# A change to a kernel

A Trainium2 kernel in Tile. Each change is traced through the code before it is run; then its result is given, and at the end why.

## The inputs

From the reference program:

~~~python
D_MODEL = 1024
BATCH = 1
SEQ = 2048
DEPTH = 1
N_META = 16
BLOCK = 128
WINDOW = 128
HEAD_DIM = 64
ATT_Q_HEADS = D_MODEL // HEAD_DIM
ATT_KV_HEADS = max(ATT_Q_HEADS // 8, 1)
ATT_GROUP = ATT_Q_HEADS // ATT_KV_HEADS
ATT_WIDTH = ATT_Q_HEADS * HEAD_DIM
ATT_KV_WIDTH = ATT_KV_HEADS * HEAD_DIM
ROPE_THETA = 10000.0
RWKV_HEAD = 64
RWKV_HEADS = D_MODEL // RWKV_HEAD
RWKV_WIDTH = RWKV_HEADS * RWKV_HEAD
DECAY_LORA = 64
ICLR_LORA = 64
RWKV_SHIFT_WIDTH = 3 * RWKV_WIDTH + DECAY_LORA + ICLR_LORA
RMS_EPS = 1e-6
GN_EPS = 64e-5
NEG_INF = -1e30
SPLIT_SIZES = (ATT_WIDTH, ATT_KV_WIDTH, ATT_KV_WIDTH, ATT_WIDTH, RWKV_WIDTH, RWKV_WIDTH, RWKV_WIDTH, DECAY_LORA, ICLR_LORA, RWKV_WIDTH, D_MODEL, D_MODEL)
IN_WIDTH = 2 * ATT_WIDTH + 2 * ATT_KV_WIDTH + 4 * RWKV_WIDTH + DECAY_LORA + ICLR_LORA + 2 * D_MODEL
kernel_name = 'hybrid_swa_sink_rwkv7_gated_merge'
_drawn_inputs = setup_inputs
def setup_inputs(seed: int = 0) -> dict:
    key = jax.random.key(seed)
    ks = jax.random.split(key, 20)
    f32 = jnp.float32
    def nrm(k, shape, s):
        return jax.random.normal(k, shape, f32) * s
    L = DEPTH
    return {
        'x': nrm(ks[0], (BATCH, SEQ, D_MODEL), 1.0),
        'meta_tokens': nrm(ks[1], (N_META, D_MODEL), 1.0),
        'norm_w': 1.0 + nrm(ks[2], (L, D_MODEL), 0.05),
        'w_in': nrm(ks[3], (L, D_MODEL, IN_WIDTH), D_MODEL ** -0.5),
        'att_sinks': nrm(ks[4], (L, ATT_Q_HEADS), 1.0),
        'rk_mu': jax.random.uniform(ks[5], (L, RWKV_SHIFT_WIDTH), f32, 0.0, 1.0),
        'rk_w0': jax.random.uniform(ks[6], (L, RWKV_WIDTH), f32, -6.0, -1.0),
        'rk_w2': nrm(ks[7], (L, DECAY_LORA, RWKV_WIDTH), 0.1),
        'rk_a0': nrm(ks[8], (L, RWKV_WIDTH), 0.5),
        'rk_a2': nrm(ks[9], (L, ICLR_LORA, RWKV_WIDTH), 0.5 * ICLR_LORA ** -0.5),
        'rk_k_k': 0.85 + nrm(ks[10], (L, RWKV_WIDTH), 0.05),
        'rk_k_a': 1.0 + nrm(ks[11], (L, RWKV_WIDTH), 0.05),
        'rk_r_k': nrm(ks[12], (L, RWKV_HEADS, RWKV_HEAD), 0.1),
        'rk_ln_w': 1.0 + nrm(ks[13], (L, RWKV_WIDTH), 0.05),
        'rk_ln_b': nrm(ks[14], (L, RWKV_WIDTH), 0.01),
        'w_branch_att': nrm(ks[15], (L, ATT_WIDTH, D_MODEL), ATT_WIDTH ** -0.5),
        'w_branch_rwkv': nrm(ks[16], (L, RWKV_WIDTH, D_MODEL), RWKV_WIDTH ** -0.5),
        'w_out': nrm(ks[17], (L, D_MODEL, D_MODEL), D_MODEL ** -0.5),
        'final_norm_w': 1.0 + nrm(ks[18], (D_MODEL,), 0.05),
    }
def setup_inputs(seed=0):
    import zlib
    import numpy as np
    out = dict(_drawn_inputs(seed))
    spreads = {}
    factors = {'att_sinks': 37.835,
     'rk_w2': 4.74,
     'rk_k_k': 10.205,
     'rk_k_a': 3.175,
     'rk_ln_w': 3.577,
     'rk_ln_b': 27.452}
    for name, (base, spread) in spreads.items():
        noise = np.random.default_rng([zlib.crc32(name.encode()), seed]).standard_normal(out[name].shape)
        drawn = base * np.exp(spread * noise) if base else spread * noise
        out[name] = __import__('jax').numpy.asarray(drawn.astype(out[name].dtype))
    for name, factor in factors.items():
        out[name] = (out[name] * factor).astype(out[name].dtype)
    return out
~~~

## The kernel

This version passes the check below. Parts that the changes do not touch are left out, as marked.

~~~python
import math
from contextlib import ExitStack
import numpy as np
import concourse.bass as bass
import concourse.tile as tile
from concourse import mybir
from concourse._compat import with_exitstack
F32 = mybir.dt.float32
F32R = mybir.dt.float32r
F16 = mybir.dt.float16
BF16 = mybir.dt.bfloat16
I32 = mybir.dt.int32
AF = mybir.ActivationFunctionType
ALU = mybir.AluOpType
AX = mybir.AxisListType
PSUM = bass.MemoryType.PSUM
DRAM = bass.MemoryType.DRAM
P = 128
D = 1024
KT = D // P
SEQ = 2048
META = 16
T = SEQ + META
NH = 16
C = 64
CAP = 5 * C
GC = 9
COL = {}
# ... lines 29 to 33 left out
DECAY = math.exp(-0.5)
RSQRT_MAGIC = 1597463007.0
EXPONENT = 0x7F800000
W3 = {"k": "k", "r": "r", "v": "v", "lo": "v"}
PR = {"mu_r": 0, "mu_k": 8, "mu_v": 16, "mu_lo": 24, "w0": 32, "a0": 40, "k_k": 48, "k_a": 56, "r_k": 64,
      "ln_w": 72, "ln_b": 80}
NPR = 88
class K:
    def __init__(self, tc, ins, scratch):
        self.tc, self.nc = tc, tc.nc
        self.i = ins
        self.s = scratch
        self.pin = True
    def mm(self, *a, **k):
        r = self.nc.tensor.matmul(*a, **k)
        return self.tc.keep_in_program_order(r) if self.pin else r
    def tr(self, *a):
        r = self.nc.tensor.transpose(*a)
        return self.tc.keep_in_program_order(r) if self.pin else r
    def constants(self, ctx):
        nc, tc, i = self.nc, self.tc, self.i
        c = ctx.enter_context(tc.tile_pool(name="const", bufs=1))
        self.cpool = c
        def ones(shape, name):
            t = c.tile(shape, F32, name=name, tag=name)
            nc.gpsimd.memset(t, 1.0)
            return t
        def keep(t, pattern, base, mult, op, fill=0.0):
            nc.gpsimd.affine_select(out=t, in_=t, pattern=pattern, compare_op=op, fill=fill, base=base,
                                    channel_multiplier=mult)
        self.ident = ones([P, P], "ident")
        keep(self.ident, [[-1, P]], 0, 1, ALU.is_equal)
        self.two = ones([P, 2], "two")
        nc.gpsimd.memset(self.two[0:64, 1:2], 0.0)
        nc.gpsimd.memset(self.two[64:128, 0:1], 0.0)
        self.mA = ones([P, P], "mA")
        for r0 in (0, 64):
            keep(self.mA[r0:r0 + 64, 0:64], [[1, 64]], -1, -1, ALU.is_ge)
            keep(self.mA[r0:r0 + 64, 64:128], [[1, 64]], 0, -1, ALU.is_ge)
        self.one_row = ones([1, P], "one_row")
        self.scan1 = c.tile([P, CAP], BF16, name="scan1", tag="scan1")
        nc.gpsimd.memset(self.scan1, 1.0)
        nc.gpsimd.memset(self.scan1.rearrange("p (c t) -> p c t", t=C)[:, :, 0:1], 0.0)
        self.eps = c.tile([P, 1], F32, name="eps", tag="eps")
        nc.gpsimd.memset(self.eps, 1e-6)
    def params(self):
        nc, tc, i, c = self.nc, self.tc, self.i, self.cpool
        with tc.tile_pool(name="par", bufs=1, side="right") as pool, tc.tile_pool(name="par_ps", bufs=1, space=PSUM, side="right") as pp:
            rows = pool.tile([P, P], F32, name="rows")
# ... lines 83 to 88 left out
            pt = pp.tile([P, P], F32, name="pt")
            self.tr(pt, rows, self.ident)
            self.par = c.tile([P, NPR], F32, name="par", tag="par")
            nc.vector.tensor_copy(self.par, pt[:, :NPR])
        self.mu2 = c.tile([P, 25, 2], F32, name="mu2", tag="mu2")
        nc.vector.tensor_copy(self.mu2[:, :, 0], self.par[:, 0:25])
        nc.vector.tensor_scalar(self.mu2[:, :, 1], self.par[:, 0:25], -1.0, 1.0, op0=ALU.mult, op1=ALU.add)
        self.hp = c.tile([P, 32], F32, name="hp", tag="hp")
# ... lines 97 to 99 left out
    def pcol(self, name, p):
        return self.par[:, PR[name] + p:PR[name] + p + 1]
    def fetch(self, key):
        nc = self.nc
        name, p = key
        c0 = COL[name] + p * P
        if name in W3:
            raw = self.w3pool.tile([P, KT, P], F32, name="wraw", tag="wraw", bufs=2)
        else:
            raw = self.wpool.tile([P, KT, P], F32, name="wraw", tag="wraw", bufs=1)
        nc.sync.dma_start(raw, self.i["w_in"][0, :, c0:c0 + P].rearrange("(k p) c -> p k c", p=P))
        self.wraw[key] = raw, None, None
    def measure(self, key):
# ... lines 113 to 116 left out
        sc = self.wpool.tile([P, 8], F32, name="wsc", tag="wsc", bufs=8)
# ... lines 118 to 121 left out
        row = self.wdr.tile([1, P], F32, name="wm", tag="wm")
        all_ = self.wpool.tile([P, P], F32, name="wall", tag="wall", bufs=2)
# ... lines 124 to 126 left out
    def ready(self, key):
# ... lines 128 to 142 left out
        hi = pool.tile([P, KT, P], F16, name="whi", tag="whi" + tag)
        lo = pool.tile([P, KT, P], F16, name="wlo", tag="wlo" + tag)
# ... lines 145 to 152 left out
    def w_in(self, name, p):
        key = name, p
        if key not in self.wready:
            self.ready(key)
        return self.wready.pop(key)
    def proj(self, out, w, c0, c1):
        hi, lo = w[:2]
        n = 0
        for k in range(KT):
            for a, b in ((hi, self.uh), (hi, self.ul), (lo, self.uh)):
                self.mm(out, lhsT=a[:, k], rhs=b[:, k, c0:c1], start=(n == 0), stop=(n == 3 * KT - 1))
                n += 1
            if k < KT - 1:
                yield c1 - c0
    def u_scale(self, ctx):
        nc, tc, i = self.nc, self.tc, self.i
        pool = ctx.enter_context(tc.tile_pool(name="u", bufs=1))
        self.uh = pool.tile([P, KT, 2 + T], F16, name="uh", tag="uh")
        self.ul = pool.tile([P, KT, 2 + T], F16, name="ul", tag="ul")
        self.ud = pool.tile([P, 1], F32, name="ud", tag="ud")
        self.hd = {n: self.cpool.tile([P, 8], F32, name="hd", tag="hd" + n) for n in ("ga", "gr")}
    def make_u(self):
        nc, tc, i = self.nc, self.tc, self.i
        p1, p2, ps = self.u1, self.u2, self.ups
        nw = p1.tile([P, D], F32, name="nw")
        nc.sync.dma_start(nw, i["norm_w"].to_broadcast((P, D)))
        sc = p1.tile([P, 4], F32, name="usc")
# ... lines 180 to 190 left out
        def turn(x, n, c0):
            for g in range(2):
                pt = ps.tile([P, 4, P], F32, name="pt", tag="pt")
                for k in range(4):
                    kk = 4 * g + k
                    self.tr(pt[:, k, :n], x[:n, kk * P:(kk + 1) * P], self.ident[:n, :n])
                h = self.uh[:, 4 * g:4 * g + 4, c0:c0 + n]
                nc.scalar.activation(h, pt[:, :, :n], AF.Copy, scale=us)
                nc.vector.scalar_tensor_tensor(self.ul[:, 4 * g:4 * g + 4, c0:c0 + n], pt[:, :, :n], us, h, op0=ALU.mult,
                                               op1=ALU.subtract)
        ahead = []
        for src, n, c0 in jobs:
            x = p2.tile([P, D], F32, name="x", tag="x", bufs=6)
            nc.sync.dma_start(x[:n], src)
            sq = p2.tile([P, D], F32, name="sq", tag="sq")
            ss = p2.tile([P, 1], F32, name="ss", tag="ss", bufs=4)
# ... lines 207 to 217 left out
    def mus(self, w, idx, pool):
        t = pool.tile([P, 2], F32, name="mus", tag="mus", bufs=8)
        self.nc.vector.tensor_scalar(t, self.mu2[:, idx, :], w[2], None, op0=ALU.mult)
        return t
    def mix(self, z, pz, n, pad, mu):
        nc = self.nc
        if pad:
            nc.gpsimd.memset(z[:, 0:pad], 0.0)
        nc.scalar.activation(z[:, pad:pad + n], pz[:, 2:2 + n], AF.Identity, scale=mu[:, 1:2])
        nc.vector.scalar_tensor_tensor(z[:, pad:pad + n], pz[:, 1:1 + n], mu[:, 0:1], z[:, pad:pad + n], op0=ALU.mult,
                                       op1=ALU.add)
    def span(self, c, n):
        if c == 0:
            return 0, META + (n - 1) * C, C - META
        return META + (c - 1) * C, META + (c + n - 1) * C, 0
    def first(self, pairs, fills, outer):
# ... lines 234 to 238 left out
        with ExitStack() as ctx:
            self.wpool = ctx.enter_context(tc.tile_pool(name="w", bufs=2))
            self.wdr = ctx.enter_context(tc.tile_pool(name="wd", bufs=4, space=DRAM))
            right = ctx.enter_context(ExitStack())
            self.p3 = right.enter_context(tc.tile_pool(name="r3", bufs=2, side="right"))
            self.w3pool = right.enter_context(tc.tile_pool(name="w3", bufs=1, side="right"))
            lo = self.lo = self.p3.tile([P, (T + C - META)], F32, name="lo", tag="lo", bufs=1)
            with ExitStack() as c2:
                self.u1 = c2.enter_context(tc.tile_pool(name="u1", bufs=1))
                self.u2 = c2.enter_context(tc.tile_pool(name="u2", bufs=2))
                self.ups = c2.enter_context(tc.tile_pool(name="ups", bufs=3, space=PSUM))
                pq = c2.enter_context(tc.tile_pool(name="uq", bufs=3, space=PSUM))
# ... lines 251 to 258 left out
                def project(nm, c, n):
                    if nm not in w:
                        w[nm] = self.w_in(nm, 0)
                    pz = pq.tile([P, 512], F32, name="pz", tag="pz")
# ... lines 263 to 266 left out
                    else:
                        yield from self.proj(pz[:, :n - c], w[nm], 2 + c, 2 + n)
                        t = self.u2.tile([P, 512], F32, name="t", tag="t")
# ... lines 270 to 302 left out
            self.p2 = ctx.enter_context(tc.tile_pool(name="r2", bufs=2))
            self.dr = ctx.enter_context(tc.tile_pool(name="rd", bufs=2, space=DRAM))
            self.pq = ctx.enter_context(tc.tile_pool(name="rq", bufs=2, space=PSUM))
            self.px = ctx.enter_context(tc.tile_pool(name="rx", bufs=1, space=PSUM))
            self.pa = right.enter_context(tc.tile_pool(name="ra", bufs=3, space=PSUM, side="right"))
# ... lines 308 to 319 left out
            for s in range(len(todo) + 1):
# ... lines 321 to 336 left out
                else:
                    p, gi = todo[s]
                    g = {"p": p, "gi": gi, "chunks": groups[gi], "g0": groups[gi][0][0],
                         "gn": sum(n for _, n in groups[gi]), "z": z}
                    nxt = todo[s + 1][0] if gi == n4 - 1 and s + 1 < len(todo) else None
                    tracks.append((self.prepare(g), [1, 1] + [1] * 16, 0.0, 0.45))
                    tracks.append((self.inverse(g), [8] + [1] * 32, 0.45, 1.0))
                    upto = (total - 3) * (s + 1) // len(todo) if s + 1 < len(todo) else total
                    if gi == 0:
                        upto = max(upto, 4 * (queue.index(("gr", p)) + 1))
# ... lines 347 to 361 left out
    def units(self, n):
        for _ in range(n):
            next(self.br)
            yield 768
    def mixed(self, steps, n, proj, nxt, w3, z, soon):
        self.w3next = w3
        a = max(n - 1, (n + 1) // 2)
# ... lines 369 to 395 left out
        at = 0
# ... lines 397 to 406 left out
    def w3(self, p):
        r = {}
        for n, (nm, mun) in enumerate((("k", "mu_k"), ("r", "mu_r"), ("v", "mu_v"))):
            w = self.w_in(nm, p)
            r[nm] = w, self.mus(w, PR[mun] + p, self.wpool)
        return r
    def projections(self, p, grp, w3, z):
        for c, n in grp:
            a, b, pad = self.span(c, n)
            for nm in "krv":
                w, mu = w3[nm]
                pz = self.pq.tile([P, 512], F32, name="pz", tag="pz")
                yield from self.proj(pz[:, :b - a + 2], w, a, b + 2)
                zt = self.p3.tile([P, CAP], F32, name="z" + nm, tag="z" + nm, bufs=3)
                self.mix(zt, pz, b - a, pad, mu)
                z[nm, p, c] = zt
                yield b - a + 2
    def fill_steps(self, tiles):
        nc = self.nc
        for n, (nm, m) in enumerate(tiles):
            w = self.w_in(nm, m)
            d, hd = w[2:]
            for s in range(4):
# ... lines 430 to 433 left out
                pz = self.pq.tile([P, 512], F32, name="pz", tag="pz")
                yield from self.proj(pz, w, c0, c0 + 512)
                t = self.wpool.tile([P, 512], F32, name="ft", tag="ft")
# ... lines 437 to 444 left out
    def prepare(self, g):
        nc, tc, i, p2, px = self.nc, self.tc, self.i, self.p2, self.px
        p, g0, gn, z, lo = g["p"], g["g0"], g["gn"], g["z"], self.lo
        if g["gi"] == 0:
            lw = self.lw = self.p3.tile([P, P], F32, name="lw", tag="lw")
            nc.sync.dma_start(lw[0:64], i["rk_w2"][0, :, p * P:(p + 1) * P])
            nc.sync.dma_start(lw[64:128], i["rk_a2"][0, :, p * P:(p + 1) * P])
            S = self.S[p] = p2.tile([P, P], F32, name="S", tag="S")
            nc.gpsimd.memset(S, 0.0)
        lw = self.lw
        AR = g["AR"] = p2.tile([P, GC, 2, C], F32, name="AR", tag="AR")
        Am = g["Am"] = p2.tile([P, GC, 2, P], F32, name="Am", tag="Am")
        BT = g["BT"] = p2.tile([P, GC, P], F32, name="BT", tag="BT")
        VS = g["VS"] = p2.tile([P, GC, P], F32, name="VS", tag="VS")
        bv = g["bv"] = p2.tile([P, GC * C], F32, name="bv", tag="bv")
        DC = g["DC"] = p2.tile([P, GC], F32, name="DC", tag="DC")
        sq = self.p3.tile([P, GC * C], F32, name="sq", tag="BK", bufs=1)
        off = 0
        blocks = []
        for c, n in g["chunks"]:
            w = n * C
            nc.scalar.activation(sq[:, off:off + w], z["k", p, c][:, :w], AF.Square, scale=self.pcol("k_k", p))
            blocks += [off + min(b, w - P) for b in range(0, w, P)]
            off += w
        parts = [self.part(g, c, n) for c, n in g["chunks"]]
        nb = 2 * len(blocks)
        pa = self.pa.tile([P, 512], F32, name="pa", tag="aux")
        for j, b in enumerate(blocks):
            for r in (0, 64):
                self.mm(pa[r:r + 64, 2 * j:2 * j + 2], lhsT=sq[:, b + r:b + r + 64], rhs=self.two, start=True, stop=True)
        y = self.p3.tile([P, 10], F32, name="yn", tag="yn")
        nc.vector.tensor_scalar(y[:, :nb], pa[:, :nb], 1e-24, None, op0=ALU.max)
        self.rsqrt_small(y[:, :nb], 0.0, p2)
        g["y"] = [y[:, :nb - 4], y[:, nb - 4:nb]]
        yield
        for j in (0, 0, 0, 0, 0, 1, 1, 0, 0, 0, 0, 1, 1, 1, 1, 1, 1):
            next(parts[j], None)
            yield
    def spread(self, v, w, tags):
        r = []
        for j in range(0, w, 2 * P):
            nb = min(2, -(-(w - j) // P))
            x = self.p3.tile([P, CAP], F32, name="hx", tag=tags.pop(0), bufs=1)
            x = x[:, :nb * P].rearrange("p (b c) -> p b c", c=C)
            self.nc.scalar.copy(x, v[:, j // 64:j // 64 + 2 * nb].unsqueeze(2).to_broadcast((P, 2 * nb, C)))
            r += [x[:, 2 * n:2 * n + 2].rearrange("p b c -> p (b c)") for n in range(nb)]
        return r
    def heads(self, out, x, w):
        for j, xj in enumerate(x):
            b = min(j * P, w - P)
            self.tr(out[:, b:b + P], xj, self.ident)
    def part(self, g, c, n):
        nc, tc, i, p2, px = self.nc, self.tc, self.i, self.p2, self.px
        p, g0, z, lo, lw = g["p"], g["g0"], g["z"], self.lo, self.lw
        AR, Am, BT, VS, bv, DC = (g[nm] for nm in ("AR", "Am", "BT", "VS", "bv", "DC"))
        cg = c - g0
        w = n * C
        v3 = lambda t: t[:, :w].rearrange("p (c t) -> p c t", t=C)
        zk, zr, zv = (z[nm, p, c] for nm in "krv")
        def tmp(nm, bufs=1):
            return self.p3.tile([P, CAP], F32, name=nm, tag=nm, bufs=bufs)
        pa = self.pa.tile([P, 512], F32, name="pa", tag="aux")
# ... lines 507 to 510 left out
        L = tmp("L")
        nc.vector.tensor_tensor_scan(L[:, :w], self.scan1[:, :w], ld[:, :w], 0.0, op0=ALU.mult, op1=ALU.add)
        Dt = self.p3.tile([P, CAP // C, C + 1], F32, name="Dt", tag="Dt", bufs=1)
# ... lines 514 to 519 left out
        pa = self.pa.tile([P, 512], F32, name="pa", tag="aux")
# ... lines 521 to 534 left out
        pa = self.pa.tile([P, 512], F32, name="pa", tag="aux")
        self.heads(pa, hx, w)
        y = tmp("L")
        nc.vector.scalar_tensor_tensor(y[:, :w], zk[:, :w], self.pcol("k_k", p), pa[:, :w], op0=ALU.mult,
                                       op1=ALU.mult)
        BK = self.p3.tile([P, CAP // C, 2, C], F32, name="BK", tag="BK", bufs=1)
        nc.vector.tensor_tensor(BK[:, :n, 0, :], v3(kp), v3(Di), op=ALU.mult)
        nc.vector.tensor_tensor(BK[:, :n, 1, :], v3(y), v3(ta), op=ALU.mult)
        nc.vector.scalar_tensor_tensor(AR[:, cg:cg + n, 0, :], v3(y), -1.0, Dt[:, :n, 0:C], op0=ALU.mult,
                                       op1=ALU.mult)
        nc.gpsimd.tensor_tensor(AR[:, cg:cg + n, 1, :], v3(zr), Dt[:, :n, 1:C + 1], op=ALU.mult)
        yield
        for c1 in range(0, n, 4):
            c2 = min(n, c1 + 4)
            pt = self.pa.tile([P, 4, P], F32, name="pt", tag="aux")
            for j in range(c1, c2):
                self.tr(pt[0:64, j - c1, :], zv[:, j * C:(j + 1) * C], self.ident)
            nc.scalar.copy(VS[0:64, cg + c1:cg + c2, :], pt[0:64, :c2 - c1, :])
        yield
        nb = -(-w // P)
        pa = self.pa.tile([P, 512], F32, name="pa", tag="aux")
# ... lines 556 to 559 left out
        bn = self.p3.tile([P, 6], F32, name="bn", tag="bn")
# ... lines 561 to 563 left out
        for c1 in range(0, n, 4):
            c2 = min(n, c1 + 4)
            pt = self.pa.tile([P, 4, P], F32, name="pt", tag="aux")
            for j in range(c1, c2):
                self.tr(pt[:, j - c1, :], BK[:, j], self.ident)
            nc.scalar.copy(BT[:, cg + c1:cg + c2, :], pt[:, :c2 - c1, :])
        yield
        pa = self.pa.tile([P, 512], F32, name="pa", tag="aux")
# ... lines 572 to 576 left out
        for c1 in range(0, n, 4):
            c2 = min(n, c1 + 4)
            m = c2 - c1
            pA = [self.pa.tile([P, 4, P], F32, name="pA", tag="aux") for _ in range(2)]
            for j in range(c1, c2):
                for h in range(2):
                    hs = slice(64 * h, 64 * h + 64)
                    self.mm(pA[h][:, j - c1, :], lhsT=BK[hs, j], rhs=AR[hs, cg + j], start=True, stop=True)
            for h in range(2):
                nc.vector.tensor_tensor(Am[:, cg + c1:cg + c2, h, :], pA[h][:, :m, :],
                                        self.mA.unsqueeze(1).to_broadcast((P, m, P)), op=ALU.mult)
            if c2 < n:
                yield
    def inverse(self, g):
        nc, p2, gn, Am = self.nc, self.p2, g["gn"], g["Am"]
        n = 4 * gn
        Q = P // n
        W = -(-32 // Q)
        d1 = self.dr.tile([4 * GC, 32, 32], F32, name="d1", tag="d1")
        d2 = self.dr.tile([4 * GC, 32, 32], F32, name="d2", tag="d2")
        TM = g["TM"] = p2.tile([P, 2 * GC, C], F32, name="TM", tag="TM")
        ni = 2 * gn
        for b in range(2):
            nc.sync.dma_start(d1[b * ni:b * ni + ni].rearrange("c s t -> s c t"),
                              Am[64 + 32 * b:96 + 32 * b, :gn, :, 32 * b:32 * b + 32].rearrange("s c h t -> s (c h) t"))
        M = self.p3.tile([P, 32, 32], F32, name="M", tag="M", bufs=1)
        Y = self.p3.tile([P, 11, 32], F32, name="Y", tag="Y", bufs=1)[:, :W]
        X = self.p3.tile([P, 11 * 31], F32, name="X", tag="X", bufs=1)
        for q in range(Q):
            nc.sync.dma_start(M[q * n:(q + 1) * n], d1[:n])
        nc.sync.dma_start(Y, self.i["unit"][Q - 3, :, :W * 32].rearrange("p (w t) -> p w t", t=32))
        yield
        r = slice(0, Q * n)
        for j in range(31):
            m, k = j // Q + 1, 31 - j
            x = X[r, :m * k].rearrange("p (m k) -> p m k", k=k)
            nc.vector.tensor_tensor(x, Y[r, :m, j:j + 1].to_broadcast((Q * n, m, k)),
                                    M[r, j:j + 1, j + 1:32].to_broadcast((Q * n, m, k)), op=ALU.mult)
            nc.vector.tensor_tensor(Y[r, :m, j + 1:32], Y[r, :m, j + 1:32], x, op=ALU.add)
            yield
        for q in range(Q):
            w = -(-(32 - q) // Q)
            nc.sync.dma_start(d2[:n, q::Q, :], Y[q * n:(q + 1) * n, :w])
        nc.gpsimd.memset(TM[32:64, :ni, 0:32], 0.0)
        for r0, b, c0 in ((0, 0, 0), (96, 1, 0), (32, 1, 32)):
            nc.sync.dma_start(TM[r0:r0 + 32, :ni, c0:c0 + 32], d2[b * ni:b * ni + ni].rearrange("c s t -> s c t"))
    def chain_stages(self, g):
        return [1] * (3 * -(-g["gn"] // 8)) + [1, 1, 2] * g["gn"]
    def chain(self, g):
        nc, p2, px = self.nc, self.p2, self.px
        p, g0, gn, Am, TM, AR, VS, BT, DC, bv = (g[n] for n in ("p", "g0", "gn", "Am", "TM", "AR", "VS", "BT", "DC", "bv"))
        S = self.S[p]
        ni = 2 * gn
        for c1 in range(0, ni, 16):
            c2 = min(ni, c1 + 16)
            pt = px.tile([P, 16, 32], F32, name="pt", tag="tr")
            for j in range(c1, c2):
                self.tr(pt[0:32, j - c1, :], TM[0:32, j, 0:32], self.ident[0:32, 0:32])
            nc.scalar.copy(TM[64:96, c1:c2, 0:32], pt[0:32, :c2 - c1, :])
            yield
            pt = px.tile([P, 16, 32], F32, name="pt", tag="tr")
            for j in range(c1, c2):
                self.mm(pt[96:128, j - c1, :], lhsT=Am[64:96, j // 2, j % 2, 32:64],
                                 rhs=TM[64:96, j, 0:32], start=True, stop=True)
            nc.scalar.copy(TM[96:128, c1:c2, 32:64], pt[96:128, :c2 - c1, :])
            yield
            pt = px.tile([P, 16, 32], F32, name="pt", tag="tr")
# ... lines 644 to 648 left out
        for cg in range(gn):
            SD = p2.tile([P, P], F32, name="SD", tag="SD")
            with self.tc.high_priority():
                nc.scalar.mul(SD, S, DC[:, cg:cg + 1])
            G = px.tile([P, P], F32, name="G", tag="G")
            self.mm(G, lhsT=AR[:, cg], rhs=S, start=True, stop=False, skip_group_check=True)
            for h in range(2):
                hc = slice(64 * h, 64 * h + 64)
                self.mm(G[:, hc], lhsT=Am[0:64, cg, h, :], rhs=VS[0:64, cg, hc], start=False, stop=False,
                                 skip_group_check=True)
            R = p2.tile([64, P], F32, name="R", tag="R")
            with self.tc.high_priority():
                nc.vector.tensor_copy(R, G[0:64])
            yield
            X2 = px.tile([P, 192], F32, name="X2", tag="X2")
            for h in range(2):
                hc = slice(64 * h, 64 * h + 64)
                self.mm(X2[64:128, hc], lhsT=TM[0:64, 2 * cg + h, :], rhs=R[:, hc], start=True, stop=True)
            with self.tc.high_priority():
                nc.vector.tensor_copy(VS[64:128, cg, :], X2[64:128, 0:128])
            yield
            for h in range(2):
                hc = slice(64 * h, 64 * h + 64)
                self.mm(X2[hc, 128:192], lhsT=BT[:, cg, hc], rhs=VS[:, cg, hc], start=True, stop=True)
            for h in range(2):
                hc = slice(64 * h, 64 * h + 64)
                self.mm(G[64:128, hc], lhsT=Am[64:128, cg, h, 64:128], rhs=VS[64:128, cg, hc],
                                 start=False, stop=(h == 1), skip_group_check=True)
            for h in range(2):
                hc = slice(64 * h, 64 * h + 64)
                with self.tc.high_priority():
                    nc.vector.scalar_tensor_tensor(S[hc, hc], X2[hc, 128:192], DC[hc, cg:cg + 1], SD[hc, hc],
                                                   op0=ALU.mult, op1=ALU.add)
            ca = g0 + cg - 1
            if ca < 0:
                yield
                continue
            if ca % 8 == 0:
                yt = g["yt"] = p2.tile([P, 4, 2, C], F32, name="yt", tag="yt", bufs=1)
                bs = g["bs"] = p2.tile([P, 8, 8], F32, name="bs", tag="bs")
            blk = ca // 2
            nc.scalar.copy(yt[64 * (ca % 2):64 * (ca % 2) + 64, blk % 4], G[64:128].rearrange("p (h d) -> p h d", h=2))
            if ca % 2 == 1:
                for h in range(2):
                    j = 2 * (blk % 4) + h
# ... lines 694 to 696 left out
    def norm(self, g):
        nc, p2, px = self.nc, self.p2, self.px
        p, g0, gn, yt, bs, bv = (g[n] for n in ("p", "g0", "gn", "yt", "bs", "bv"))
        self.rsqrt_small(bs[:, :, 7], 64e-5, p2)
        c0 = (g0 + gn - 9) * C
        th = self.wpool.tile([P, 512], F32, name="th", tag="ft")
        nc.sync.dma_start(th, self.s["gr"][p * P:(p + 1) * P, c0:c0 + 512])
        pt = px.tile([P, 4, P], F32, name="pt", tag="tr")
# ... lines 705 to 716 left out
    def rsqrt_small(self, v, eps, pool):
        nc = self.nc
        n = v.shape[1]
        w = pool.tile([P, 4, 16], F32, name="rs", tag="rs")
        a, y, t = (w[:, j, :n] for j in range(3))
        yi = w[:, 1, :n].bitcast(I32)
        nc.vector.tensor_scalar(a, v, eps, None, op0=ALU.add)
        nc.vector.tensor_scalar(yi, a.bitcast(I32), -0.5, RSQRT_MAGIC, op0=ALU.mult, op1=ALU.add)
        for it in range(3):
            nc.vector.tensor_tensor(t, y, y, op=ALU.mult)
            nc.vector.scalar_tensor_tensor(t, t, -0.5, a, op0=ALU.mult, op1=ALU.mult)
            nc.vector.scalar_tensor_tensor(v if it == 2 else y, t, 1.5, y, op0=ALU.add, op1=ALU.mult)
    def attention(self, ctx):
        nc, tc, i = self.nc, self.tc, self.i
        N, NB = 256, 2
        p1 = ctx.enter_context(tc.tile_pool(name="a1", bufs=1))
        p2 = ctx.enter_context(tc.tile_pool(name="a2", bufs=2))
        pss = ctx.enter_context(tc.tile_pool(name="ass", bufs=1, space=PSUM))
        pst = ctx.enter_context(tc.tile_pool(name="ast", bufs=1, space=PSUM))
        mc = p1.tile([P, P], F32, name="mc")
# ... lines 737 to 739 left out
        mp = p1.tile([P, P], F32, name="mp")
        nc.vector.tensor_scalar(mp, mc, -1.0, 1.0, op0=ALU.mult, op1=ALU.add)
        mqf = p1.tile([P, P], F32, name="mqf")
# ... lines 743 to 745 left out
        mq = p1.tile([P, 4, P], I32, name="mq")
        for h in range(4):
            nc.vector.tensor_copy(mq[:, h, :], mqf)
        neg = p1.tile([P, P], F32, name="neg")
        nc.gpsimd.memset(neg, -1e30)
        mz = p1.tile([P, P], I32, name="mz")
        nc.gpsimd.memset(mqf[:, P - META:P], 0.0)
        nc.vector.tensor_copy(mz, mqf)
        sink = p1.tile([P, NH], F32, name="sink")
        nc.sync.dma_start(sink, i["att_sinks"].to_broadcast((P, NH)))
        sinks = p1.tile([P, 4, 2, 2], F32, name="sinks")
        nc.vector.tensor_copy(sinks, sink.rearrange("p (q a e) -> p q e a", a=2, e=2))
        def tables(x0, n):
            cs = p2.tile([P, 2, N], F32, name="cs", tag="cs")
            nc.sync.dma_start(cs[:, :, :n], i["rope"][:, :, x0:x0 + n].rearrange("a p c -> p a c"))
            return cs
        def rope_load(src, r0, m, c0, n, tag):
            raw, rot = (p2.tile([P, m, N], F32, name=tag + str(j), tag=tag + str(j), bufs=1) for j in range(2))
            raw, rot = raw[:, :, :n], rot[:, :, :n]
            x = src[r0:r0 + m * P, c0:c0 + n].rearrange("(m p) c -> p m c", p=P)
            nc.sync.dma_start(raw, x)
            for a in range(4):
                b = 32 * (a ^ 1)
                nc.sync.dma_start(rot[32 * a:32 * a + 32], x[b:b + 32])
            return raw, rot
        def rope(raw, rot, cs):
            m, n = raw.shape[1:]
            cos, sin = (cs[:, a:a + 1, :n].to_broadcast((P, m, n)) for a in range(2))
            nc.gpsimd.tensor_tensor(raw, raw, cos, op=ALU.mult)
            nc.vector.tensor_tensor(rot, rot, sin, op=ALU.mult)
            nc.gpsimd.tensor_tensor(raw, raw, rot, op=ALU.add)
        halves = [(h, slice(64 * h, 64 * h + 64), slice(64 - 64 * h, 128 - 64 * h)) for h in range(2)]
        def keys(a, n, cs, kh, kl, vt, first):
            k = rope_load(self.s["ka"], 0, 1, a, n, "lk")
            vT = p2.tile([P, N], F32, name="vT", tag="vT")
# ... lines 781 to 798 left out
            pt = pst.tile([P, 4, P], F32, name="pt", tag="pt", bufs=2)
# ... lines 800 to 802 left out
        def both(a, b):
            for _ in zip(a, b):
                yield
            next(b, None)
        def window(seg, last):
            kh, kl = (p2.tile([P, 2, P + N], F32R, name=nm, tag=nm) for nm in ("kh", "kl"))
            vt = p2.tile([P, 1 + NB, P], F32, name="vt", tag="vt")
# ... lines 810 to 820 left out
        def queries(seg, quad, w):
            c0, r0 = seg * N, quad * 2 * P
            x = rope_load(self.s["q"], r0, 2, c0, N, "lq")
            yield
            rope(*x, w[3])
            yield
            q = p2.tile([P, 2, 2, N], F32R, name="qs", tag="qs")
            for h, r, r2 in halves:
                nc.scalar.copy(q[r, :, h, :], x[0][r])
                nc.gpsimd.tensor_tensor(q[r2, :, h, :], x[0][r], q[r, :, h, :].bitcast(F32), op=ALU.subtract)
            yield q
        def gate(seg, quad):
            c0, r0 = seg * N, quad * 2 * P
            g = p2.tile([P, 2, N], F32, name="g", tag="g", bufs=3)
            nc.sync.dma_start(g, self.s["ga"][r0:r0 + 2 * P, c0:c0 + N].rearrange("(t p) c -> p t c", p=P))
            return g
        def scores(it):
# ... lines 838 to 841 left out
            s = pss.tile([P, 4, 2 * P], F32, name="s", tag="s")
# ... lines 843 to 848 left out
            m = it["m"] = p2.tile([P, 4, P], F32, name="m", tag="m", bufs=4)
# ... lines 850 to 854 left out
            st = p2.tile([P, 20], F32, name="st", tag="st", bufs=3)
# ... lines 856 to 865 left out
        def normalise(it):
            m = it["m"]
            sm, es, rc = it["st"]
            nc.vector.tensor_tensor(sm, sm, es, op=ALU.add)
            nc.vector.reciprocal(rc, sm)
            nc.vector.tensor_tensor(m, m, rc.unsqueeze(2).to_broadcast((P, 4, P)), op=ALU.mult)
        def turn(it):
            pt = pst.tile([P, 4, P], F32, name="pt", tag="pt", bufs=2)
            for j in range(4):
                self.tr(pt[:, j, :], it["m"][:, j, :], self.ident)
            pp = it["pp"] = p2.tile([P, 4, P], F32, name="pp", tag="pp")
            pc = it["pc"] = p2.tile([P, 4, P], F32, name="pc", tag="pc")
            nc.vector.tensor_tensor(pc, pt, mc.unsqueeze(1).to_broadcast((P, 4, P)), op=ALU.mult)
            nc.vector.tensor_tensor(pp, pt, mp.unsqueeze(1).to_broadcast((P, 4, P)), op=ALU.mult)
        def values(it):
            vt, bb = it["w"][2], it["bb"]
            kvs = slice(64 * (it["quad"] // 2), 64 * (it["quad"] // 2) + 64)
            o = pst.tile([P, 2, P], F32, name="o", tag="o")
# ... lines 884 to 947 left out
    def load_split(self, src, shape, name, pool, bufs):
        nc = self.nc
        raw = self.bpools[-1].tile(shape, F32, name="raw", tag="raw", bufs=4 if len(self.bpools) == 2 else 1)
        nc.sync.dma_start(raw, src)
        hi = pool.tile(shape, F32R, name=name + "h", tag=name + "h", bufs=bufs)
        lo = pool.tile(shape, F32R, name=name + "l", tag=name + "l", bufs=bufs)
        def split():
            nc.scalar.copy(hi, raw)
            (nc.gpsimd if name == "x" else nc.vector).tensor_tensor(lo, raw, hi.bitcast(F32), op=ALU.subtract)
        return hi, lo, split
    def load_x(self, src, s):
        r, splits = [], []
        pool = self.bpools[self.nx % 2]
        self.nx += 1
        for h in range(2):
            hi, lo, split = self.load_split(src[h * 512:h * 512 + 512, s * 256:s * 256 + 256].rearrange("(k p) c -> p k c", p=P),
                                     [P, 4, 256], "x", pool, 2)
            splits.append(split)
            r += [(hi[:, k], lo[:, k]) for k in range(4)]
        return r, splits
    def load_w(self, m, name):
        w = self.i[name][0]
        if name == "w_out":
            src = w[m * P:(m + 1) * P, :].rearrange("p (k c) -> p k c", c=P)
        else:
            src = w[:, m * P:(m + 1) * P].rearrange("(k p) c -> p k c", p=P)
        early = m < 4
        return self.load_split(src, [P, KT, P], "w", self.bpools[0 if early else 1], 4 if early else 8 - 4)
    def product(self, out, pairs):
        n, last = 0, 3 * len(pairs) - 1
        for (ah, al), (bh, bl) in pairs:
            for a, b in ((ah, bh), (ah, bl), (al, bh)):
                self.mm(out, lhsT=a, rhs=b, start=(n == 0), stop=(n == last))
                n += 1
            yield
    def begin(self, outer):
        nc, tc = self.nc, self.tc
        self.bpools = [outer.enter_context(tc.tile_pool(name="b1", bufs=2, side="right"))]
        self.bq = outer.enter_context(tc.tile_pool(name="bq", bufs=3, space=PSUM, side="right"))
# ... lines 987 to 1000 left out
    def branches(self, outer):
# ... lines 1002 to 1006 left out
        for nm, nxt, gate, dst in (("rw", "w_branch_att", "mr", "mg"), ("att", "w_out", "ma", "mm")):
            for s in range(n):
                cs = slice(s * 256, s * 256 + 256)
                for m in range(8):
# ... lines 1011 to 1016 left out
                    if m % 2 == 0:
                        rs = lambda t, m=m: t[m * P:(m + 2) * P, cs].rearrange("(j p) c -> p j c", p=P)
                        g = p1.tile([P, 2, 256], F32, name="g", tag="g")
                        nc.sync.dma_start(g, rs(self.s[gate]))
                        if nm == "att":
                            r = p2.tile([P, 2, 256], F32, name="r", tag="r")
                            nc.sync.dma_start(r, rs(self.s["mg"]))
                    pz = pq.tile([P, 256], F32, name="pz", tag="pz")
# ... lines 1025 to 1049 left out
    def output(self, ctx, out):
        nc, tc, i = self.nc, self.tc, self.i
        p1 = ctx.enter_context(tc.tile_pool(name="o1", bufs=1))
        p2 = ctx.enter_context(tc.tile_pool(name="o2", bufs=2))
        pq = ctx.enter_context(tc.tile_pool(name="oq", bufs=2, space=PSUM))
        fw = p1.tile([P, D], F32, name="fw")
# ... lines 1056 to 1058 left out
        for b in range(SEQ // P):
# ... lines 1060 to 1067 left out
            xr = p2.tile([P, D], F32, name="xr", tag="xr")
            nc.sync.dma_start(xr, i["x"][0, rows, :])
            pz = pq.tile([P, 2, 512], F32, name="po", tag="po")
# ... lines 1071 to 1076 left out
            ss = p2.tile([P, 1], F32, name="ss", tag="ss")
# ... lines 1078 to 1082 left out
SCRATCH = {n: D for n in ("q", "ga", "gr", "ma", "mr", "att", "rw", "mg", "mm")}
@with_exitstack
def hybrid(ctx: ExitStack, tc: tile.TileContext, ins, out):
    dp = ctx.enter_context(tc.tile_pool(name="dram", bufs=1, space=DRAM))
    s = {}
    for n, rows in list(SCRATCH.items()) + [("ka", P), ("va", P)]:
        s[n] = dp.tile([rows, SEQ if n in SCRATCH else T], F32, name="s_" + n, tag="s_" + n)
    k = K(tc, ins, s)
    k.constants(ctx)
    with ExitStack() as c2:
        with ExitStack() as c1:
            k.S = {}
# ... lines 1095 to 1097 left out
        k.bpools.append(c2.enter_context(tc.tile_pool(name="b2", bufs=2)))
# ... lines 1099 to 1110 left out
def rope_tables():
    inv = (1.0 / (np.float32(10000.0) ** (np.arange(32, dtype=np.float32) / np.float32(32)))).astype(np.float32)
    ang = np.arange(T, dtype=np.float32)[None, :] * inv[:, None]
    cos, sin = np.cos(ang).astype(np.float32), np.sin(ang).astype(np.float32)
    return np.stack([np.tile(cos, (4, 1)), np.concatenate([-sin, sin, -sin, sin])]).astype(np.float32)
_INS = ["x", "meta_tokens", "norm_w", "w_in", "att_sinks", "rk_mu", "rk_w0", "rk_w2", "rk_a0", "rk_a2", "rk_k_k",
        "rk_k_a", "rk_r_k", "rk_ln_w", "rk_ln_b", "w_branch_att", "w_branch_rwkv", "w_out", "final_norm_w"]
def extra_inputs():
    unit = np.zeros((2, P, 352), np.float32)
    for j, (q, n) in enumerate(((3, 36), (4, 32))):
        for r in range(q * n):
            for i in range(-(-32 // q)):
                if q * i + r // n < 32:
                    unit[j, r, 32 * i + q * i + r // n] = 1.0
    return {"rope": rope_tables(), "unit": unit}
def kernel(**inputs):
# ... lines 1127 to 1132 left out
    for name, a in given.items():
        arrays[f"in_{name}"] = a
        args[name] = nc.dram_tensor(f"in_{name}", a.shape, mybir.dt.from_np(a.dtype), kind="ExternalInput").ap()
    out = nc.dram_tensor("out", (SEQ, D), F32, kind="ExternalOutput").ap()
# ... lines 1137 to 1141 left out
~~~

## The check

Each version is built for the chip and then run in the instruction-level simulator with its race detector on. The run must end, and the outputs must be finite and agree with the reference within bounds. A version can fail by a data race, a semaphore race, a deadlock, NaN or inf, wrong values, a read of memory that it has not written, or a refusal by the build. The simulator fills memory that was never written with NaN and refuses most reads of bytes that still belong to an earlier tile. Tile gives a tile its slot at its first write; tiles of one tag take their slots in the order in which the code first writes them, while other ready work may be reordered; a deadlock over slots is found when the kernel is built.

## Change 1, to the kernel above

~~~diff
--- before.py
+++ after.py
@@ -339,6 +339,8 @@
                     g = {"p": p, "gi": gi, "chunks": groups[gi], "g0": groups[gi][0][0],
                          "gn": sum(n for _, n in groups[gi]), "z": z}
                     nxt = todo[s + 1][0] if gi == n4 - 1 and s + 1 < len(todo) else None
+                    if prev is not None and gi:
+                        prev["next"] = g
                     tracks.append((self.prepare(g), [1, 1] + [1] * 16, 0.0, 0.45))
                     tracks.append((self.inverse(g), [8] + [1] * 32, 0.45, 1.0))
                     upto = (total - 3) * (s + 1) // len(todo) if s + 1 < len(todo) else total
@@ -449,13 +451,13 @@
             lw = self.lw = self.p3.tile([P, P], F32, name="lw", tag="lw")
             nc.sync.dma_start(lw[0:64], i["rk_w2"][0, :, p * P:(p + 1) * P])
             nc.sync.dma_start(lw[64:128], i["rk_a2"][0, :, p * P:(p + 1) * P])
-            S = self.S[p] = p2.tile([P, P], F32, name="S", tag="S")
-            nc.gpsimd.memset(S, 0.0)
         lw = self.lw
-        AR = g["AR"] = p2.tile([P, GC, 2, C], F32, name="AR", tag="AR")
-        Am = g["Am"] = p2.tile([P, GC, 2, P], F32, name="Am", tag="Am")
+        Q = g["Q"] = p2.tile([P, GC, 3, P], F32, name="Q", tag="Q")
         BT = g["BT"] = p2.tile([P, GC, P], F32, name="BT", tag="BT")
         VS = g["VS"] = p2.tile([P, GC, P], F32, name="VS", tag="VS")
+        if g["gi"] == 0:
+            for h in (slice(0, 64), slice(64, P)):
+                nc.gpsimd.memset(VS[h, 0, h], 0.0)
         bv = g["bv"] = p2.tile([P, GC * C], F32, name="bv", tag="bv")
         DC = g["DC"] = p2.tile([P, GC], F32, name="DC", tag="DC")
         sq = self.p3.tile([P, GC * C], F32, name="sq", tag="BK", bufs=1)
@@ -496,7 +498,8 @@
     def part(self, g, c, n):
         nc, tc, i, p2, px = self.nc, self.tc, self.i, self.p2, self.px
         p, g0, z, lo, lw = g["p"], g["g0"], g["z"], self.lo, self.lw
-        AR, Am, BT, VS, bv, DC = (g[nm] for nm in ("AR", "Am", "BT", "VS", "bv", "DC"))
+        Q, BT, VS, bv, DC = (g[nm] for nm in ("Q", "BT", "VS", "bv", "DC"))
+        AR = Q[:, :, 0].rearrange("p c (x t) -> p c x t", t=C)
         cg = c - g0
         w = n * C
         v3 = lambda t: t[:, :w].rearrange("p (c t) -> p c t", t=C)
@@ -537,19 +540,22 @@
         y = tmp("L")
         nc.vector.scalar_tensor_tensor(y[:, :w], zk[:, :w], self.pcol("k_k", p), pa[:, :w], op0=ALU.mult,
                                        op1=ALU.mult)
-        BK = self.p3.tile([P, CAP // C, 2, C], F32, name="BK", tag="BK", bufs=1)
+        BK = self.p3.tile([P, CAP // C, 3, C], F32, name="BK", tag="BK", bufs=1)
         nc.vector.tensor_tensor(BK[:, :n, 0, :], v3(kp), v3(Di), op=ALU.mult)
+        nc.scalar.copy(BK[:, :n, 2, :], BK[:, :n, 0, :])
         nc.vector.tensor_tensor(BK[:, :n, 1, :], v3(y), v3(ta), op=ALU.mult)
         nc.vector.scalar_tensor_tensor(AR[:, cg:cg + n, 0, :], v3(y), -1.0, Dt[:, :n, 0:C], op0=ALU.mult,
                                        op1=ALU.mult)
         nc.gpsimd.tensor_tensor(AR[:, cg:cg + n, 1, :], v3(zr), Dt[:, :n, 1:C + 1], op=ALU.mult)
+        nc.scalar.copy(Q[64:P, cg:cg + n, 2, :], Q[64:P, cg:cg + n, 0, :])
         yield
         for c1 in range(0, n, 4):
             c2 = min(n, c1 + 4)
             pt = self.pa.tile([P, 4, P], F32, name="pt", tag="aux")
             for j in range(c1, c2):
                 self.tr(pt[0:64, j - c1, :], zv[:, j * C:(j + 1) * C], self.ident)
-            nc.scalar.copy(VS[0:64, cg + c1:cg + c2, :], pt[0:64, :c2 - c1, :])
+            for r, r2 in ((slice(64, P), slice(0, 64)), (slice(0, 64), slice(64, P))):
+                nc.scalar.copy(VS[r, cg + c1:cg + c2, r2], pt[0:64, :c2 - c1, r2])
         yield
         nb = -(-w // P)
         pa = self.pa.tile([P, 512], F32, name="pa", tag="aux")
@@ -565,7 +571,8 @@
             c2 = min(n, c1 + 4)
             pt = self.pa.tile([P, 4, P], F32, name="pt", tag="aux")
             for j in range(c1, c2):
-                self.tr(pt[:, j - c1, :], BK[:, j], self.ident)
+                for h, r in enumerate((slice(0, 64), slice(64, P))):
+                    self.tr(pt[:, j - c1, r], BK[r, j, 1 - h:3 - h].rearrange("p x t -> p (x t)"), self.ident[r, r])
             nc.scalar.copy(BT[:, cg + c1:cg + c2, :], pt[:, :c2 - c1, :])
         yield
         pa = self.pa.tile([P, 512], F32, name="pa", tag="aux")
@@ -581,14 +588,18 @@
             for j in range(c1, c2):
                 for h in range(2):
                     hs = slice(64 * h, 64 * h + 64)
-                    self.mm(pA[h][:, j - c1, :], lhsT=BK[hs, j], rhs=AR[hs, cg + j], start=True, stop=True)
+                    self.mm(pA[h][:, j - c1, :], lhsT=BK[hs, j, 1 - h:3 - h].rearrange("p x t -> p (x t)"),
+                            rhs=Q[hs, cg + j, 2 * h], start=True, stop=True)
             for h in range(2):
-                nc.vector.tensor_tensor(Am[:, cg + c1:cg + c2, h, :], pA[h][:, :m, :],
-                                        self.mA.unsqueeze(1).to_broadcast((P, m, P)), op=ALU.mult)
+                for r0 in (0, 64):
+                    r = slice(r0, r0 + 64)
+                    slot = 1 if r0 == 64 * h else 2 * h
+                    nc.vector.tensor_tensor(Q[r, cg + c1:cg + c2, slot, :], pA[h][r, :m, :],
+                                            self.mA[r].unsqueeze(1).to_broadcast((64, m, P)), op=ALU.mult)
             if c2 < n:
                 yield
     def inverse(self, g):
-        nc, p2, gn, Am = self.nc, self.p2, g["gn"], g["Am"]
+        nc, p2, gn, Q_ = self.nc, self.p2, g["gn"], g["Q"]
         n = 4 * gn
         Q = P // n
         W = -(-32 // Q)
@@ -597,8 +608,10 @@
         TM = g["TM"] = p2.tile([P, 2 * GC, C], F32, name="TM", tag="TM")
         ni = 2 * gn
         for b in range(2):
-            nc.sync.dma_start(d1[b * ni:b * ni + ni].rearrange("c s t -> s c t"),
-                              Am[64 + 32 * b:96 + 32 * b, :gn, :, 32 * b:32 * b + 32].rearrange("s c h t -> s (c h) t"))
+            for h in range(2):
+                r = 64 * h + 32 * b
+                nc.sync.dma_start(d1[b * ni + h:b * ni + ni:2].rearrange("c s t -> s c t"),
+                                  Q_[r:r + 32, :gn, 1, 32 * b:32 * b + 32])
         M = self.p3.tile([P, 32, 32], F32, name="M", tag="M", bufs=1)
         Y = self.p3.tile([P, 11, 32], F32, name="Y", tag="Y", bufs=1)[:, :W]
         X = self.p3.tile([P, 11 * 31], F32, name="X", tag="X", bufs=1)
@@ -624,20 +637,21 @@
         return [1] * (3 * -(-g["gn"] // 8)) + [1, 1, 2] * g["gn"]
     def chain(self, g):
         nc, p2, px = self.nc, self.p2, self.px
-        p, g0, gn, Am, TM, AR, VS, BT, DC, bv = (g[n] for n in ("p", "g0", "gn", "Am", "TM", "AR", "VS", "BT", "DC", "bv"))
-        S = self.S[p]
+        p, g0, gn, Q, TM, VS, BT, DC = (g[n] for n in ("p", "g0", "gn", "Q", "TM", "VS", "BT", "DC"))
+        T1 = (slice(0, 32), slice(32, 64)), (slice(64, 96), slice(0, 32))
         ni = 2 * gn
         for c1 in range(0, ni, 16):
             c2 = min(ni, c1 + 16)
             pt = px.tile([P, 16, 32], F32, name="pt", tag="tr")
             for j in range(c1, c2):
                 self.tr(pt[0:32, j - c1, :], TM[0:32, j, 0:32], self.ident[0:32, 0:32])
-            nc.scalar.copy(TM[64:96, c1:c2, 0:32], pt[0:32, :c2 - c1, :])
+            for h, (r, cs) in enumerate(T1):
+                nc.scalar.copy(TM[r, c1 + h:c2:2, cs], pt[0:32, h:c2 - c1:2, :])
             yield
             pt = px.tile([P, 16, 32], F32, name="pt", tag="tr")
             for j in range(c1, c2):
-                self.mm(pt[96:128, j - c1, :], lhsT=Am[64:96, j // 2, j % 2, 32:64],
-                                 rhs=TM[64:96, j, 0:32], start=True, stop=True)
+                r, cs = T1[j % 2]
+                self.mm(pt[96:128, j - c1, :], lhsT=Q[r, j // 2, 1, 32:64], rhs=TM[r, j, cs], start=True, stop=True)
             nc.scalar.copy(TM[96:128, c1:c2, 32:64], pt[96:128, :c2 - c1, :])
             yield
             pt = px.tile([P, 16, 32], F32, name="pt", tag="tr")
@@ -648,37 +662,35 @@
             yield
         for cg in range(gn):
             SD = p2.tile([P, P], F32, name="SD", tag="SD")
+            nxt = VS[:, cg + 1] if cg + 1 < gn else g["next"]["VS"][:, 0] if g.get("next") else None
             with self.tc.high_priority():
-                nc.scalar.mul(SD, S, DC[:, cg:cg + 1])
+                nc.scalar.mul(SD, VS[:, cg], DC[:, cg:cg + 1])
+            halves = slice(0, 64), slice(64, P)
             G = px.tile([P, P], F32, name="G", tag="G")
-            self.mm(G, lhsT=AR[:, cg], rhs=S, start=True, stop=False, skip_group_check=True)
-            for h in range(2):
-                hc = slice(64 * h, 64 * h + 64)
-                self.mm(G[:, hc], lhsT=Am[0:64, cg, h, :], rhs=VS[0:64, cg, hc], start=False, stop=False,
-                                 skip_group_check=True)
+            for h, r in enumerate(halves):
+                self.mm(G[:, r], lhsT=Q[:, cg, 2 * h], rhs=VS[:, cg, r], start=(h == 0), stop=False,
+                        skip_group_check=True)
             R = p2.tile([64, P], F32, name="R", tag="R")
             with self.tc.high_priority():
                 nc.vector.tensor_copy(R, G[0:64])
             yield
-            X2 = px.tile([P, 192], F32, name="X2", tag="X2")
-            for h in range(2):
-                hc = slice(64 * h, 64 * h + 64)
-                self.mm(X2[64:128, hc], lhsT=TM[0:64, 2 * cg + h, :], rhs=R[:, hc], start=True, stop=True)
+            X2 = px.tile([P, P], F32, name="X2", tag="X2")
+            for h, r in enumerate(halves):
+                self.mm(X2[r, 0:64], lhsT=TM[0:64, 2 * cg + h, :], rhs=R[:, r], start=True, stop=True)
             with self.tc.high_priority():
-                nc.vector.tensor_copy(VS[64:128, cg, :], X2[64:128, 0:128])
-            yield
-            for h in range(2):
-                hc = slice(64 * h, 64 * h + 64)
-                self.mm(X2[hc, 128:192], lhsT=BT[:, cg, hc], rhs=VS[:, cg, hc], start=True, stop=True)
-            for h in range(2):
-                hc = slice(64 * h, 64 * h + 64)
-                self.mm(G[64:128, hc], lhsT=Am[64:128, cg, h, 64:128], rhs=VS[64:128, cg, hc],
-                                 start=False, stop=(h == 1), skip_group_check=True)
-            for h in range(2):
-                hc = slice(64 * h, 64 * h + 64)
-                with self.tc.high_priority():
-                    nc.vector.scalar_tensor_tensor(S[hc, hc], X2[hc, 128:192], DC[hc, cg:cg + 1], SD[hc, hc],
-                                                   op0=ALU.mult, op1=ALU.add)
+                nc.vector.tensor_copy(VS[0:64, cg, 0:64], X2[0:64, 0:64])
+                nc.scalar.copy(VS[64:P, cg, 64:P], X2[64:P, 0:64])
+            yield
+            for r in halves:
+                self.mm(X2[r, 64:P], lhsT=BT[:, cg, r], rhs=VS[:, cg, r], start=True, stop=True)
+            for h, r in enumerate(halves):
+                self.mm(G[64:128, r], lhsT=Q[r, cg, 1, 64:128], rhs=VS[r, cg, r], start=False, stop=(h == 1),
+                        skip_group_check=True)
+            if nxt is not None:
+                for r in halves:
+                    with self.tc.high_priority():
+                        nc.vector.scalar_tensor_tensor(nxt[r, r], X2[r, 64:P], DC[r, cg:cg + 1], SD[r, r], op0=ALU.mult,
+                                                       op1=ALU.add)
             ca = g0 + cg - 1
             if ca < 0:
                 yield
@@ -1091,7 +1103,6 @@
     k.constants(ctx)
     with ExitStack() as c2:
         with ExitStack() as c1:
-            k.S = {}
             k.u_scale(c1)
             k.first(range(8), [(n, m) for n in ("q", "ga", "mr", "ma") for m in range(8)], c2)
         br = k.br
~~~

### Trace

1. Hunks in order.
- first: `prev["next"] = g` when `gi` is non-zero.
- prepare: `S` is removed; `AR` and `Am` merge into `Q` [128,9,3,128]; memset of the diagonal blocks of `VS[:, 0]` at `gi == 0`.
- part: `AR` is a view of slot 0; `BK` grows to 3 slots, slot 2 copies slot 0; `Q[64:128, :, 2]` copies slot 0.
- part: V goes to the off-diagonal blocks of `VS`.
- part: the `BK` transpose splits in two, from partitions 0:64 and 64:128, into one `pt` (tag "aux", one bank).
- part: new `lhsT`/`rhs` for `pA[h]`; four masked writes into `Q`.
- inverse: four DMAs from slot 1 into `d1`.
- chain: table `T1`; new places in `TM`; `lhsT` from `Q`; output `pt[96:128]` (tag "tr").
- chain loop: state in `VS`; new `G` group; `X2` is [128,128], evacuated by VectorE and ScalarE.
- hybrid: `k.S` is removed.

2. Space. `Q` takes 9·3·128·4 = 13824 bytes; `AR` (4608) plus `Am` (9216) made 13824. `S` frees 2·512 bytes. `BK` takes 5·3·64·4 = 3840 against 2560 (`sq`, same tag, 2304). Net growth is 256 bytes per partition. `X2` still fills one bank.

3. Layout of `BK`. With k in slot 0, b in slot 1, k in slot 2: h=0 takes `1:3` = [b,k], h=1 takes `0:2` = [k,b]; both are 128 contiguous columns. So `pA[0]` has b rows at 0:64, `pA[1]` has b rows at 64:128. `mA` carries the same pattern on both halves, so `self.mA[r]` fits either.

4. Layout of `Q` after the masks. h=0, r0=0: slot 1, rows 0:64, b rows of head 0. h=0, r0=64: slot 0, rows 64:128, k rows of head 0. h=1, r0=0: slot 2, rows 0:64, k rows of head 1. h=1, r0=64: slot 1, rows 64:128, b rows of head 1. Is the AR of head 1 lost when slot 0 rows 64:128 are overwritten? The copy `Q[64:P, cg:cg + n, 2, :]` is traced earlier, Tile orders the read before the overwrite, and `rhs=Q[hs, cg + j, 2 * h]` reads slot 2 for h=1. All six half-slots have a writer.

5. `G`. h=0: contraction over [AR0; k rows] against `VS[:, cg, 0:64]` = [state 0; V0]. V0 comes from `VS[64:P, .., 0:64]` ← `pt[0:64, .., 0:64]`. h=1: [k rows; AR1] against [V1; state 1]. Both match the old sum. `start=(h == 0)` clears the bits of the bank on all four quadrants, h=1 finds columns 64:128 clear and overwrites, and the late matmuls on `G[64:128, r]` add on set bits.

6. State hand-over. cg=0 of `gi == 0` reads the memset blocks. `SD` reads all of `VS[:, cg]`: the diagonal from memset or `nxt`, the off-diagonal from part. cg=3 writes the diagonal of `VS[:, 4]`; cg=gn-1 writes `g["next"]["VS"][:, 0]`. `SD` is taken before U overwrites the diagonal. `g["next"]["VS"]` exists only if prepare has started by then; `weave` and most of `first` are left out. Tag "VS" has two slots and two groups are live, so the count fits.

7. `BT` and `X2`. `BT[:, cg, 0:64]` has rows [b;k] against [U0;V0]; `BT[:, cg, 64:128]` has [k;b] against [V1;U1]. `X2[r, 64:P]` with `start=True` clears bits only, after the copies of columns 0:64. VectorE reads quadrants 0-1 and ScalarE quadrants 2-3 of the `X2` bank; different quadrants of one bank may be accessed together.

8. inverse. `d1[b*ni + h : b*ni + ni : 2]` holds gn entries, index 2c+h, the old `(c h)` order. Source rows are 0, 64 (b=0) and 32, 96 (b=1) of slot 1, the diagonal 32-blocks of the b rows, correct by step 4.

9. `TM`. Even j: the transposed block goes to `TM[0:32, j, 32:64]`; odd j: `TM[64:96, j, 0:32]`. With gn=9, ni=18: trip c1=0 has 8 even and 8 odd, trip c1=16 has j=16 and j=17; counts agree on both sides of the copy. `TM[0:32, j, 32:64]` serves as scratch; its final write lies in lines 644 to 648, which are left out.

10. The split transpose. A transpose is a matmul whose row tile follows the start partition of its operands. For j=0: h=0 reads `BK[0:64, ..]`, `ident[0:64, 0:64]` and writes `pt[:, 0, 0:64]`; h=1 reads `BK[64:128, ..]`, `ident[64:128, 64:128]` and writes `pt[:, 0, 64:128]`. `pt` is 4·128·4 = 2048 bytes, one bank, and both write all four quadrants of it. The Trainium skill, "PSUM — Partial Sum Buffer", states that different row tiles may not access one bank at the same time, that software must synchronise them, and that such writes into one bank × quadrant were measured to raise the collision error. Does anything separate them? `keep_in_program_order` gives queue order, and Tile gives two TensorE instructions on one bank queue order only. The Trainium skill, "TensorE: Matmul & The Clock Gate", states that matmuls start and end in order but that those on distinct row groups run concurrently, starting about 4 ns apart. No other engine's access stands between h=0 and h=1: the ScalarE copy to `BT` comes after the whole j loop. The old single transpose used all 128 rows. The neighbouring `pA` loop gives each row half a tile of its own, which is the separation missing here. The pair is an unordered write-write on one PSUM bank, on every j of every part.

11. The same pattern in chain. j=0 has `lhsT=Q[0:32, ..]`, j=1 has `lhsT=Q[64:96, ..]`, back to back, both into quadrant 3 of the bank of `pt[96:128, j - c1, :]`, 32 columns each. The old code used rows 64:96 throughout. This is a second conflict.

12. And a third. `G[64:128, r]` takes `lhsT=Q[r, cg, 1, 64:128]` from rows 0:64, then rows 64:128, into quadrants 2-3 of the bank of `G`, with nothing between them. The old code used rows 64:128 for both heads.

13. Weighing. Values, shapes, written bytes and space trace clean on the printed lines. Three places put TensorE writes from different row tiles into one bank × quadrant with queue order only. The transposes of step 10 come first, in the first part of the first group, on every schedule; steps 11 and 12 follow. Whether the builder reports this before the race detector is not shown, and the Trainium skill does not say. The forecast is a data race in the form of a PSUM bank conflict at the `BT` transposes.

Verdict before the run: it fails with a data race (chance of passing: 17 in 100).

### Result

The version failed with a data race.

~~~text
PsumBankConflict: PSUM bank conflict (core 0): PE WRITE(pt_1600) and the earlier PE WRITE(pt_1600) both use PSUM bank 6, partitions 0-31, and nothing orders them: the earlier instruction is PE instruction #1396 and engine PE is only synchronized with PE instructions through #1369. PSUM collision: two Tensor Engine matmuls from different row tiles (stationary operands at SBUF partitions 0 and 64, tiling mode 64x128) write the same PSUM bank quadrant (partitions 0-127 and 0-127) without ordering. The PE array runs different row tiles of one tiling mode concurrently; on trn2 this is NRT error 1004 (PSUM_COLLISION) at 4 or more fp32 columns per matmul and silently wrong sums at 1-2 columns.
Prior Instruction I-1601 :  PE Matmult wait:S[Activation_49]>=132 out=[dt.float32@pt_1600_set:[[512, 128], [1, 64]]] in=[dt.float32@ident_71_set:[[128, 64], [1, 64]], dt.float32@BK_1520_set+64:[[960, 64], [1, 128]]] start_tensor_calc=True stop_tensor_calc=True is_transpose=True tile_size=(64, 128) tile_position=(0, 0) 
Current Instruction I-1602 :  PE Matmult out=[dt.float32@pt_1600_set+64:[[512, 128], [1, 64]]] in=[dt.float32@ident_71_set+8256:[[128, 64], [1, 64]], dt.float32@BK_1520_set+61440:[[960, 64], [1, 128]]] start_tensor_calc=True stop_tensor_calc=True is_transpose=True tile_size=(64, 128) tile_position=(64, 0) 
~~~

## Trying a fix

Step 10 found it: I-1601 and I-1602 are the h=0 and h=1 transposes for `BT`, from `BK` partitions 0 and 64 in 64x128 mode, both writing `pt_1600` in bank 6, with PE synchronized only through #1369. Steps 11 and 12 name two more places, mended too.

~~~diff
--- before.py
+++ after.py
@@ -573,5 +573,6 @@
             for j in range(c1, c2):
                 for h, r in enumerate((slice(0, 64), slice(64, P))):
-                    self.tr(pt[:, j - c1, r], BK[r, j, 1 - h:3 - h].rearrange("p x t -> p (x t)"), self.ident[r, r])
+                    self.mm(pt[:, j - c1, r], lhsT=BK[:, j, 1 - h:3 - h].rearrange("p x t -> p (x t)"),
+                            rhs=self.ident[:, r], start=True, stop=True)
             nc.scalar.copy(BT[:, cg + c1:cg + c2, :], pt[:, :c2 - c1, :])
         yield
@@ -649,9 +650,9 @@
                 nc.scalar.copy(TM[r, c1 + h:c2:2, cs], pt[0:32, h:c2 - c1:2, :])
             yield
-            pt = px.tile([P, 16, 32], F32, name="pt", tag="tr")
-            for j in range(c1, c2):
-                r, cs = T1[j % 2]
-                self.mm(pt[96:128, j - c1, :], lhsT=Q[r, j // 2, 1, 32:64], rhs=TM[r, j, cs], start=True, stop=True)
-            nc.scalar.copy(TM[96:128, c1:c2, 32:64], pt[96:128, :c2 - c1, :])
+            for h, (r, cs) in enumerate(T1):
+                pt = px.tile([P, 16, 32], F32, name="pt", tag="tr")
+                for j in range(c1 + h, c2, 2):
+                    self.mm(pt[96:128, j - c1, :], lhsT=Q[r, j // 2, 1, 32:64], rhs=TM[r, j, cs], start=True, stop=True)
+                nc.scalar.copy(TM[96:128, c1 + h:c2:2, 32:64], pt[96:128, h:c2 - c1:2, :])
             yield
             pt = px.tile([P, 16, 32], F32, name="pt", tag="tr")
@@ -669,5 +670,5 @@
             G = px.tile([P, P], F32, name="G", tag="G")
             for h, r in enumerate(halves):
-                self.mm(G[:, r], lhsT=Q[:, cg, 2 * h], rhs=VS[:, cg, r], start=(h == 0), stop=False,
+                self.mm(G[:, r], lhsT=Q[:, cg, 2 * h], rhs=VS[:, cg, r], start=(h == 0), stop=(h == 1 and g0 + cg == 0),
                         skip_group_check=True)
             R = p2.tile([64, P], F32, name="R", tag="R")
@@ -684,7 +685,4 @@
             for r in halves:
                 self.mm(X2[r, 64:P], lhsT=BT[:, cg, r], rhs=VS[:, cg, r], start=True, stop=True)
-            for h, r in enumerate(halves):
-                self.mm(G[64:128, r], lhsT=Q[r, cg, 1, 64:128], rhs=VS[r, cg, r], start=False, stop=(h == 1),
-                        skip_group_check=True)
             if nxt is not None:
                 for r in halves:
@@ -700,5 +698,8 @@
                 bs = g["bs"] = p2.tile([P, 8, 8], F32, name="bs", tag="bs")
             blk = ca // 2
-            nc.scalar.copy(yt[64 * (ca % 2):64 * (ca % 2) + 64, blk % 4], G[64:128].rearrange("p (h d) -> p h d", h=2))
+            for h, r in enumerate(halves):
+                self.mm(G[64:128, r], lhsT=Q[r, cg, 1, 64:128], rhs=VS[r, cg, r], start=False, stop=(h == 1),
+                        skip_group_check=True)
+                nc.scalar.copy(yt[64 * (ca % 2):64 * (ca % 2) + 64, blk % 4, h], G[64:128, r])
             if ca % 2 == 1:
                 for h in range(2):
~~~

The `BT` products now use all 128 rows, with `ident[:, r]` selecting a half. Even and odd blocks take successive "tr" tiles, separated by a copy. The two late `G` products have a ScalarE read between them, which Tile should order by bank; at `ca < 0` nobody reads them, so they are dropped. No space is added. Risks: that bank ordering, the fp32 product replacing a transpose, and faults in the state hand-over or left-out lines hidden so far. Passing is more likely than not. Chance of passing: 77 in 100.

The patched version passed the check.

The pass confirms that the patched kernel meets no bank conflict and stays within bounds in the simulator; it was not run on a chip. The patch cures the fault. It gives up the transposes of `BK` for fp32 products with `ident`, and the overlap of the even with the odd products and of the two late `G` products, each pair now parted by a ScalarE copy. No run tested one hunk alone.

## Why change 1 failed

The rule comes from the message and from the Trainium skill, "PSUM — Partial Sum Buffer": different row tiles of one tiling mode must not write one bank × quadrant without synchronisation. The earlier kernel transposed `BK[:, j]` over all 128 partitions, a single row tile.

A chip would be harmed: that page reports error 1004 at 4 or more fp32 columns, and each transpose writes 64.

The trace in hindsight. Step 10 decided it and holds. The result settles the doubt in step 13: the build accepted the kernel and the simulator reported the conflict. The faults of steps 11 and 12 were never reported, since the failing run stopped earlier; the patched version has neither, as it puts a ScalarE read of the bank between the two row tiles in both places. Step 6 rested on left-out lines for when `g["next"]["VS"]` exists, and step 9 on left-out lines for the final write of `TM[0:32, j, 32:64]`; both said so.

To carry over. When a change splits a matmul or PE transpose by partition halves, or moves its operands to different start partitions, check whether neighbouring TensorE instructions from different row tiles write the same PSUM bank × quadrant. Within one tiling mode, program order does not separate them; a bank for each row tile does, and so does one row tile for both, or a wait on another engine's read of the bank in between.
